# A change to a kernel

A Trainium2 kernel in raw Bass. Each change is traced through the code before it is run; then its result is given, and at the end why.

## The inputs

From the reference program:

~~~python
D_MODEL = 1024
BATCH = 1
SEQ = 512
DEPTH = 1
N_META = 16
SSM_WIDTH = 1024
SSM_GROUP = 16
SSM_GROUPS = SSM_WIDTH // SSM_GROUP
SSM_STATE = 64
DT_MIN = 1e-3
DT_MAX = 1e-1
HGRN_WIDTH = 1024
HGRN_HEAD_DIM = 128
HGRN_HEADS = HGRN_WIDTH // HGRN_HEAD_DIM
HGRN_CHUNK = 16
D_FF = 2816
CONV_WIDTH = 3
EPS = 1e-6
IN_COLS = SSM_WIDTH + 4 * HGRN_WIDTH + 2 * D_MODEL
GRID_W = 64
N_MEM = 256
HEAD_DIM = 64
NA_HEADS = 6
NA_WIDTH = NA_HEADS * HEAD_DIM
NA_WIN_ROWS = 8
NA_WIN_COLS = 16
RW_HEADS = 6
RW_WIDTH = RW_HEADS * HEAD_DIM
DECAY_LORA = 64
AAA_LORA = 64
GATE_LORA = 128
MEM_HEADS = 4
MEM_WIDTH = MEM_HEADS * HEAD_DIM
N_BRANCH = 3
N_EXPERTS = 16
EC_CAPACITY = 2
EXPERT_FF = 2 * D_MODEL
RMS_EPS = 1e-6
GN_EPS = 64e-5
IN_WIDTHS = (NA_WIDTH, NA_WIDTH, NA_WIDTH, RW_WIDTH, RW_WIDTH, RW_WIDTH, DECAY_LORA, AAA_LORA, GATE_LORA, MEM_WIDTH, D_MODEL, D_MODEL, D_MODEL)
D_IN = sum(IN_WIDTHS)
_drawn_inputs = setup_inputs
def setup_inputs(seed=0):
    out = dict(first_inputs(seed))
    for name, value in second_inputs(seed + 1).items():
        if name != "x":
            out[name + "_2"] = value
    return out
def setup_inputs(seed=0):
    import zlib
    import numpy as np
    out = dict(_drawn_inputs(seed))
    spreads = {}
    factors = {'ssm_lambda_re': 64.0,
     'ssm_b_re': 3.042,
     'ssm_b_im': 3.367,
     'ssm_c_re': 3.165,
     'ssm_c_im': 3.294,
     'hgrn_norm_g': 4.797,
     'ffn_norm_g': 2.764,
     'conv_b': 4.631,
     'norm_mix_g_2': 3.333,
     'norm_mem_g_2': 8.0,
     'na_rpb_2': 32.689,
     'rw_mu_w_2': 25.702,
     'rw_w2_2': 2.913,
     'rw_a0_2': 3.421,
     'rw_k_k_2': 55.52,
     'rw_k_a_2': 5.349,
     'rw_ln_g_2': 44.136,
     'rw_ln_b_2': 58.128,
     'norm_ffn_g_2': 11.905,
     'norm_final_g_2': 7.766}
    for name, (base, spread) in spreads.items():
        noise = np.random.default_rng([zlib.crc32(name.encode()), seed]).standard_normal(out[name].shape)
        drawn = base * np.exp(spread * noise) if base else spread * noise
        out[name] = jnp.asarray(drawn.astype(out[name].dtype))
    for name, factor in factors.items():
        out[name] = (out[name] * factor).astype(out[name].dtype)
    return out
~~~

## The kernel

This version passes the check below. Parts that the changes do not touch are left out, as marked.

~~~python
from contextlib import ExitStack
import itertools
import numpy as np
import concourse.bass as bass
from concourse import mybir
P = 128
ALU = mybir.AluOpType
ACT = mybir.ActivationFunctionType
F32 = mybir.dt.float32
X = mybir.AxisListType.X
D_MODEL = 1024
KT = D_MODEL // P
SEQ = 512
# ... lines 14 to 19 left out
def opener(nc, ctx, stage):
# ... lines 21 to 30 left out
    def sb(name, shape, dt=F32):
        return ctx.enter_context(nc.sbuf_tensor(f"{stage}_{name}", shape, dt))
    def ps(name, shape):
        return ctx.enter_context(nc.psum_tensor(f"{stage}_{name}", shape, F32))
    def sem(name):
        sems.append(nc.alloc_semaphore(f"{stage}_{name}", num=own[0] + len(sems)))
        return sems[-1]
# ... lines 38 to 40 left out
    nc.tensor.matmul(to, w_high, x_low, start=start, stop=False)
    nc.tensor.matmul(to, w_low, x_high, start=False, stop=False)
    return nc.tensor.matmul(to, w_high, x_high, start=False, stop=stop)
def project_chain(nc, stage, steps, out_dram, x_raw, x_high, x_low, gain, gain_dram, sq_sum, w_next, w_next_high, w_next_low,
# ... lines 45 to 51 left out
    slots = [(n, j) for n in range(len(steps)) for j in range(per_step)]
# ... lines 53 to 56 left out
    with ExitStack() as ctx:
        sb, ps, sem = opener(nc, ctx, stage)
# ... lines 59 to 102 left out
        with nc.Block() as block:
            @block.sync
            def _(sp):
                for g, (n, j) in enumerate(slots):
# ... lines 107 to 117 left out
                    if g == 2 * per_step:
                        sp.dma_start(gain[:], gain_dram).then_inc(gain_loaded, 16)
# ... lines 120 to 143 left out
            def _(act):
# ... lines 145 to 160 left out
                for g, (n, j) in enumerate(slots):
# ... lines 162 to 183 left out
                    if goes_to == "out":
# ... lines 185 to 189 left out
                        for k in range(nm * j, nm * j + nm):
                            nc.scalar.activation(x_high[:, k], res[:, k], ACT.Copy, scale=gain[:, k:k + 1]).then_inc(
# ... lines 192 to 201 left out
            def _(dve):
# ... lines 203 to 217 left out
                for g, (n, j) in enumerate(slots):
# ... lines 219 to 236 left out
                    elif epilogue == "gate_add":
                        nc.vector.tensor_tensor(flat(gate[:, s]), y_of(s), flat(gate[:, s]), ALU.mult).then_inc(gated, 1)
                        dve.wait_ge(gated, sum(steps[i][2] == "gate_add" for i, _ in slots[:g + 1]))
# ... lines 240 to 266 left out
def conv_gated_ffn(nc, stage, x_dram, x_high, x_low, sq_sum, w, w_high, w_low, w_up_dram, conv_w_dram, conv_b_dram, w_down_dram,
# ... lines 268 to 272 left out
    FT = w_up_dram.shape[0] // (2 * P)
# ... lines 274 to 276 left out
    items = FT + pieces
    with ExitStack() as ctx:
        sb, ps, sem = opener(nc, ctx, stage)
# ... lines 280 to 312 left out
        def loads_of(n):
            if n < FT:
                return 32 * (n // 2)
            return 32 * (FT // 2 - 1) + 16 * ((n - FT) // 2 + 1)
# ... lines 317 to 320 left out
        with nc.Block() as block:
# ... lines 322 to 381 left out
            def _(act):
                act.dma_start(conv_w[:], conv_w_dram).then_inc(conv_loaded, 16)
                act.dma_start(conv_b[:], conv_b_dram).then_inc(conv_loaded, 16)
                def split_w_high(n):
                    s = n % 2
                    if n >= 2:
                        act.wait_ge(w_loaded[s], loads_of(n))
# ... lines 389 to 503 left out
COLS = CHUNKS
def in_and_s5_weights(nc, stage, x_dram, gain_dram, w_dram, lam_dram, b_dram, c_dram, d_dram, eye_dram, ident_dram, ident,
# ... lines 506 to 508 left out
    with ExitStack() as ctx:
        sb, ps, sem = opener(nc, ctx, stage)
# ... lines 511 to 518 left out
        gain = sb("gain", [P, KT])
# ... lines 520 to 573 left out
        with nc.Block() as block:
            @block.sync
            def _(sp):
                sp.dma_start(gain[:], gain_dram).then_inc(gain_loaded, 16)
# ... lines 578 to 663 left out
            def _(act):
                def split_x_high(k):
                    act.wait_ge(x_loaded[k], 16)
                    nc.scalar.activation(x_high[:, k], x_raw[:, k], ACT.Copy, scale=gain[:, k:k + 1]).then_inc(
# ... lines 668 to 938 left out
def s5_tail(nc, stage, u_dram, ident, wbt, toep, ca, s_mag, table, out_dram):
    GROUPS = 8
    with ExitStack() as ctx:
        sb, ps, sem = opener(nc, ctx, stage)
        u = sb("u", [P, SSM_GROUPS, COLS])
        mags = sb("mags", [P, PAIRS, COLS])
        part = sb("part", [P, 2, 2, 4, COLS])
# ... lines 946 to 966 left out
        with nc.Block() as block:
# ... lines 968 to 1047 left out
            def _(dve):
# ... lines 1049 to 1054 left out
                for m in range(KT):
# ... lines 1056 to 1061 left out
                    for r in (RE, IM):
                        nc.vector.tensor_tensor(part[:, r], v, turns[r], ALU.mult).then_inc(part_ready, 1)
# ... lines 1064 to 1066 left out
                    nc.vector.tensor_tensor(turned_in[:, RE], part[:, RE, RE], part[:, IM, IM], ALU.add).then_inc(turned_ready, 1)
                    nc.vector.tensor_tensor(turned_in[:, IM], part[:, RE, IM], part[:, IM, RE], ALU.subtract).then_inc(
# ... lines 1069 to 1078 left out
                    for r in (RE, IM):
                        nc.vector.tensor_tensor(part[:, r], scanned[:], turns[r], ALU.mult).then_inc(back_ready, 1)
# ... lines 1081 to 1090 left out
def hgrn2(nc, stage, p_dram, lb_dram, gain_dram, ident_dram, mask_dram, out_dram, x_high, x_low, x_scale, w_dram, gates_dram):
# ... lines 1092 to 1096 left out
    RING = 3 * per_tile
# ... lines 1098 to 1101 left out
    with ExitStack() as ctx:
        sb, ps, sem = opener(nc, ctx, stage)
# ... lines 1104 to 1116 left out
        before = sb("before", [P, 2, HCHUNKS])
# ... lines 1118 to 1121 left out
        gain = sb("gain", [P, 1])
        ident = sb("ident", [P, P])
# ... lines 1124 to 1204 left out
        with nc.Block() as block:
# ... lines 1206 to 1364 left out
            def _(dve):
# ... lines 1366 to 1416 left out
                def chain(n):
# ... lines 1418 to 1425 left out
                    for j in range(per_tile):
# ... lines 1427 to 1429 left out
                        if c == 0:
                            nc.vector.tensor_copy(states[:, g % RING], kv).then_inc(state_ready, 1)
# ... lines 1432 to 1502 left out
            def _(pe):
                def turn(n):
# ... lines 1505 to 1511 left out
                    nc.tensor.transpose(bank[0:m, 0, P:2 * P], v[:, h, span(i)], ident[:]).then_inc(turn_made, 1)
# ... lines 1513 to 1556 left out
                def turn_back(n):
# ... lines 1558 to 1561 left out
                    nc.tensor.transpose(bank[:, 1, 0:m], o_scaled[0:m, n % 2], ident[0:m, 0:m]).then_inc(back_made, 1)
# ... lines 1563 to 1609 left out
RING = 4
AHEAD = 3
def attentions(nc, stage, na_dram, mem_q_dram, mem_kv_dram, bias_dram, ident_dram, y_rw, w_dram, x_high, x_low, w, w_high, w_low):
# ... lines 1613 to 1620 left out
    with ExitStack() as ctx:
        sb, ps, sem = opener(nc, ctx, stage)
# ... lines 1623 to 1628 left out
        ident = sb("ident", [P, P])
# ... lines 1630 to 1633 left out
        weights = sb("weights", [P, 2, 2, P])
# ... lines 1635 to 1671 left out
        with nc.Block() as block:
            @block.sync
            def _(sp):
                sp.dma_start(v["na"][:], na_dram[2 * NA_WIDTH:].rearrange("(c p) t -> p c t", p=P)).then_inc(v_loaded, 16)
                sp.dma_start(ident[:], ident_dram).then_inc(ident_loaded, 16)
# ... lines 1677 to 1688 left out
            def _(pe):
                def turn_values(j):
                    kind, t, part = v_tiles[j]
# ... lines 1692 to 1758 left out
            def _(dve):
# ... lines 1760 to 1764 left out
                def soften(n):
                    kind, c, t = pairs[n]
                    dve.wait_ge(scores_made, n + 1)
                    if n >= RING:
                        dve.wait_ge(p_turn_made, n - RING + 1)
                    raw = bank[:, 2 * (n % 2):2 * (n % 2) + 2, 0:KEYS]
                    if kind == "na":
                        if t == 0:
                            dve.wait_ge(bias_loaded[c], 16)
                        nc.vector.scalar_tensor_tensor(s[:, n % RING], raw, HEAD_DIM ** -0.5, bias[:, 2 * c:2 * c + 2, t],
                                                       ALU.mult, ALU.add).then_inc(scores_ready, 1)
                    else:
                        nc.vector.tensor_scalar(s[:, n % RING], raw, HEAD_DIM ** -0.5, None, ALU.mult).then_inc(scores_ready, 1)
                    dve.wait_ge(scores_ready, n + 1)
                    nc.vector.tensor_reduce(low[:, n], s[:, n % RING], X, ALU.max, negate=True).then_inc(low_ready, 1)
                def weigh(n):
# ... lines 1781 to 1787 left out
                    for e in range(2):
                        nc.vector.tensor_scalar(weights[:, n % 2, e], ident[:], inverse[:, n, e:e + 1], None, ALU.mult).then_inc(
# ... lines 1790 to 1828 left out
            def _(act):
                for dst, part in ((q["na"], 0), (k["na"], 1)):
                    act.dma_start(dst[:], na_dram[part * NA_WIDTH:(part + 1) * NA_WIDTH].rearrange(
# ... lines 1832 to 1836 left out
                for j, (kind, t, part) in enumerate(v_tiles):
                    act.wait_ge(v_turn_made, j + 1)
                    nc.scalar.copy(v_tok[:, j, 0:CT[kind] * P], bank[:, 6 + j % 2, 0:CT[kind] * P]).then_inc(v_turn_ready, 1)
                def exponentials(n):
                    act.wait_ge(low_ready, n + 1)
                    for e in range(2):
                        nc.scalar.activation(s[:, n % RING, e], s[:, n % RING, e], ACT.Exp, bias=low[:, n, e:e + 1],
# ... lines 1844 to 1901 left out
FRONT_TILES = (3 * NA_WIDTH + 3 * RW_WIDTH + 2 * P + MEM_WIDTH + 3 * D_MODEL) // P
# ... lines 1903 to 1906 left out
def front(nc, stage, h_dram, gains_dram, w_dram, par_dram, mu_l_dram, lora_dram, ident_dram, x_high, x_low, scale, ident, ar, bh,
          kh, v, bonus, ends, lat_g, x_dram, p_dram):
    K, T = D_MODEL, SEQ
    N = RW_X * T
    tiles = FRONT_UPTO
    with ExitStack() as ctx:
        sb, ps, sem = opener(nc, ctx, stage)
# ... lines 1914 to 2010 left out
        with nc.Block() as block:
            @block.sync
            def _(sp):
                sp.dma_start(gains[:], gains_dram).then_inc(gains_loaded, 16)
                for n in range(tiles):
# ... lines 2016 to 2019 left out
                    if n == 1:
                        for dst, src in ((par, par_dram), (mu_l, mu_l_dram), (lora, lora_dram)):
                            sp.dma_start(dst[:], src).then_inc(par_loaded, 16)
                        sp.dma_start(ident[:], ident_dram).then_inc(ident_loaded, 16)
# ... lines 2024 to 2205 left out
            def _(dve):
# ... lines 2207 to 2263 left out
                def mix(to, j, mu, d, parts, mixed):
                    dve.wait_ge(parts, RW_X * (d + 1))
# ... lines 2266 to 2391 left out
def rwkv7(nc, stage, ar, bh, kh, v, bonus, ends, lat_g, ident, par_dram, g2_dram, masks_dram, eyes_dram, x_high, x_low, scale,
# ... lines 2393 to 2399 left out
    with ExitStack() as ctx:
        sb, ps, sem = opener(nc, ctx, stage)
# ... lines 2402 to 2485 left out
        out_made = sem("out_made")
# ... lines 2487 to 2499 left out
        def place(s, d):
# ... lines 2501 to 2522 left out
        with nc.Block() as block:
# ... lines 2524 to 2539 left out
            def _(act):
# ... lines 2541 to 2556 left out
                def memory(i):
# ... lines 2558 to 2567 left out
                    if i == 12:
                        act.wait_ge(consts_ready, 6)
                        act.wait_ge(mem_sum_made, 1)
                        nc.scalar.activation(mem_scale[:], bank[:, 0, 0:TM], ACT.Ln, bias=eps[:, 1:2], scale=1.0 / D_MODEL).then_inc(
# ... lines 2572 to 2585 left out
                def parts(g):
# ... lines 2587 to 2608 left out
                for g in range(G):
# ... lines 2610 to 2612 left out
                    if g >= 1:
                        parts(g - 1)
# ... lines 2615 to 2634 left out
                parts(G - 1)
# ... lines 2636 to 2659 left out
            def _(pe):
# ... lines 2661 to 2684 left out
                def turn(g, x):
# ... lines 2686 to 2694 left out
                    for j, a in enumerate((bh[:, d, x, at], kh[:, d, x, at], v[:, d, x, at], ar[:, d, x, 0, at])):
                        last = nc.tensor.transpose(bank[:, TURN_BANK[x], j * P:(j + 1) * P], a, ident[:])
# ... lines 2697 to 2836 left out
                for s in range(1, RSTEPS):
                    for d in range(2):
                        chunk, j, at = place(s, d)
# ... lines 2840 to 2868 left out
            def _(dve):
# ... lines 2870 to 3002 left out
                def rest(s, d):
                    _, j, at = place(s, d)
# ... lines 3005 to 3036 left out
                for x in range(RW_X):
                    dve.wait_ge(var_rooted, x + 1)
                    nc.vector.tensor_tensor(y[:, x], y[:, x], sq[:, x], ALU.mult).then_inc(tail, 1)
                    dve.wait_ge(tail, count + 2 * x + 1)
                    nc.vector.scalar_tensor_tensor(y[:, x], y[:, x], par[:, LN_G, x:x + 1], bonus[:, x], ALU.mult,
                                                   ALU.add).then_inc(tail, 1)
                    dve.wait_ge(tail, count + 2 * x + 2)
                    dve.wait_ge(gate_made, x + 1)
# ... lines 3045 to 3051 stand in the diff
    first_k = [sum(BRANCH_K[:b]) for b in range(3)]
    tiles = 2 * KT
    with ExitStack() as ctx:
        sb, ps, sem = opener(nc, ctx, stage)
        m_high = sb("m_high", [P, KT, T], F32R)
# ... lines 3057 to 3062 left out
        gain = sb("gain", [P, KT])
# ... lines 3064 to 3078 left out
        acc_ready = sem("acc_ready")
        squared = sem("squared")
        sq_added = sem("sq_added")
        xg_ready = sem("xg_ready")
        one_ready = sem("one_ready")
        routed = sem("routed")
# ... lines 3085 to 3091 stand in the diff
            @block.sync
            def _(sp):
                for g in range(tiles):
                    if g >= 3:
                        sp.wait_ge(w_ready, g - 2)
                    if g >= 2:
# ... lines 3098 to 3103 left out
                    if g == 2:
                        sp.dma_start(gain[:], gain_dram).then_inc(small_loaded, 16)
                        sp.dma_start(router[:], router_dram).then_inc(small_loaded, 16)
                    if 0 <= g - KT + 2 < KT:
                        m = g - KT + 2
                        sp.dma_start(acc[:, m], xv[:, m]).then_inc(acc_loaded[m], 16)
# ... lines 3110 to 3118 stand in the diff
                    if g >= 1:
                        pe.wait_ge(w_ready, g)
                    if g >= 2:
                        pe.wait_ge(gated_ready, g - 1)
                    for k, b in enumerate(branch_of):
                        done = three_passes(nc, bank[:, 3 * (g % 2) + b], w_high[:, g % 2, k], w_low[:, g % 2, k], x_high[:, k],
# ... lines 3125 to 3138 left out
                def route(m):
                    pe.wait_ge(xg_ready, m + 1)
                    at = P // ROUTER_GROUPS * (m % ROUTER_GROUPS)
                    last = nc.tensor.matmul(bank[at:at + P // ROUTER_GROUPS, 6], router[:, m], xg[:, m], start=(m < ROUTER_GROUPS),
# ... lines 3143 to 3158 left out
            def _(act):
# ... lines 3160 to 3175 left out
                for g in range(KT, tiles):
# ... lines 3177 to 3182 left out
                    nc.scalar.activation(sq[:, m % 2], acc[:, m], ACT.Square).then_inc(squared, 1)
                    nc.scalar.activation(xg[:, m], acc[:, m], ACT.Copy, scale=gain[:, m:m + 1]).then_inc(xg_ready, 1)
                act.wait_ge(routed, KT)
                nc.scalar.copy(router_parts[:], bank[:, 6]).then_inc(parts_ready, 1)
            @block.vector
            def _(dve):
# ... lines 3189 to 3216 left out
                for g in range(KT, tiles):
# ... lines 3218 to 3230 left out
                    nc.vector.tensor_tensor(acc[:, m], bank[:, 3 * (g % 2)], acc[:, m], ALU.add).then_inc(acc_ready, 1)
                dve.wait_ge(squared, KT)
                dve.wait_ge(sq_added, KT - 1)
                nc.vector.tensor_tensor(sq_sum[:], sq_sum[:], sq[:, (KT - 1) % 2], ALU.add).then_inc(sq_added, 1)
                dve.wait_ge(sums_made, 1)
                nc.vector.tensor_copy(square_sums[:], bank[:, 7, 0:TT]).then_inc(parts_ready, 1)
# ... lines 3237 to 3243 stand in the diff
    HALF = 512
    FC = EXPERT_FF // HALF
    FT = HALF // P
    RING = 7
    BATCH = 4
    BATCHES = EXPERTS // BATCH
    CHUNKS_ALL = EXPERTS * FC
    WIDE = BATCH * CAPACITY
    GROUP = P // 4
    with ExitStack() as ctx:
        sb, ps, sem = opener(nc, ctx, stage)
        ring = ctx.enter_context(nc.sbuf_tensor(f"{stage}_ring", [P, RING, FT * D_MODEL], F32, align_bytes=1024))
        z_high = sb("z_high", [P, TT, D_MODEL], F32R)
# ... lines 3257 to 3263 stand in the diff
        token_scale = sb("token_scale", [P, TT])
        eps = sb("eps", [P, 1])
        logits = sb("logits", [P, TT, EXPERTS])
        high = sb("high", [P, TT])
        affinity = sb("affinity", [P, TT, EXPERTS])
# ... lines 3269 to 3274 stand in the diff
        xe = xg[:].rearrange("p k t -> p (k t)").rearrange("p (b k n) -> p b k n", b=2, k=KT)
        sq = ring[:, 0].rearrange("p (k t) -> p k t", k=KT)
        scale = ring[:, 1, 0:T]
        sums = ring[:, 2, 0:T]
        left, chosen, ones = sg[0:EXPERTS, 0], sg[0:EXPERTS, 1], router_parts[0:EXPERTS, :]
# ... lines 3280 to 3283 left out
        slot_loaded = [sem(f"slot_loaded{s}") for s in range(RING)]
# ... lines 3285 to 3303 left out
        out_made = sem("out_made")
# ... lines 3305 to 3316 left out
            return 0 if e == EXPERTS - 1 and q % 2 else 5
        parts = (gate_dram, up_dram, down_dram)
        items = []
        for n in range(CHUNKS_ALL + 1):
            if n < CHUNKS_ALL:
# ... lines 3322 to 3349 stand in the diff
                sp.wait_ge(stored, 16 * KT)
            @block.tensor
            def _(pe):
                for t in range(TT):
                    last = nc.tensor.matmul(bank[:, 0, t * EXPERTS:(t + 1) * EXPERTS], router_parts[:, t * P:(t + 1) * P], select[:],
                                            start=True, stop=True)
                last.then_inc(logits_made, 1)
                def turn_tokens(n):
# ... lines 3358 to 3360 left out
                    for j in range(4):
                        last = nc.tensor.transpose(bank[:, 2 + n % 4, j * P:(j + 1) * P],
                                                   xg[:, 4 * h + j, t * P:(t + 1) * P], ident[:])
# ... lines 3364 to 3367 left out
                for t in range(TT):
                    last = nc.tensor.transpose(bank[0:EXPERTS, 1, t * P:(t + 1) * P], affinity[:, t], ident[:])
# ... lines 3370 to 3373 left out
                for t in range(TT):
                    last = nc.tensor.transpose(bank[:, 0, t * EXPERTS:(t + 1) * EXPERTS], chosen[:, t * P:(t + 1) * P],
                                               ident[0:EXPERTS, 0:EXPERTS])
                last.then_inc(place_turned, 1)
                pe.wait_ge(z_tok_ready, 2 * TT)
                def gather(b, v):
                    to = 4 + v if b == 0 else 7
                    if b >= 1:
                        pe.wait_ge(scatter_ready, BATCH * (b - 1) + v + 1)
                    for j in range(2):
                        k = 2 * v + j
                        for t in range(TT):
                            if k == 0 and t % 2 == 0:
                                pe.wait_ge(hot_ready, 2 * b + t // 2 + 1)
                            for part in (z_low, z_high):
                                last = nc.tensor.matmul(bank[:, to, j * WIDE:(j + 1) * WIDE], part[:, t, k * P:(k + 1) * P],
                                                        hot_r[b % 2][:, t],
                                                        start=(t == 0 and part is z_low),
                                                        stop=(t == TT - 1 and part is z_high))
                    last.then_inc(xe_made, 1)
                def hidden(n, half):
                    e, s = n // FC, n % 2
                    if half == 0:
                        if n % (BATCH * FC) == 0:
                            pe.wait_ge(xe_ready, BATCH * (e // BATCH + 1))
# ... lines 3399 to 3412 stand in the diff
                def turn(n):
                    s = n % 2
                    pe.wait_ge(act_ready, n + 1)
                    if n >= 2:
                        pe.wait_ge(act_t_ready, n - 1)
                    for j in range(FT):
                        at = s * FT * CAPACITY + j * CAPACITY
                        last = nc.tensor.transpose(bank[:, 2, at:at + CAPACITY], sg[0:CAPACITY, s, j * P:(j + 1) * P],
                                                   ident[0:CAPACITY, 0:CAPACITY])
# ... lines 3422 to 3437 stand in the diff
                    pe.wait_ge(weighted, e + 1)
                    if e >= 1:
                        pe.wait_ge(xe_ready, min(BATCH * BATCHES, BATCH + e))
                        pe.wait_ge(scatter_ready, e)
                    for t in range(TT):
                        last = nc.tensor.transpose(bank[:, 7, t * P:(t + 1) * P],
                                                   hot_aff[:, e % 2, t].rearrange("p h s -> p (h s)"), ident[:])
                    last.then_inc(scatter_made, 1)
                def combine(e, q):
# ... lines 3447 to 3454 left out
                    for h in range(2):
                        last = nc.tensor.matmul(bank[:, part_bank(e, q) + h], ye[64 * h:64 * h + 64, e % 2, q * P:(q + 1) * P],
                                                scatter[64 * h:64 * h + 64, e % 2, :], start=True, stop=True)
                    last.then_inc(part_made, 1)
                for v in range(BATCH):
                    gather(0, v)
                pe.wait_ge(xe_ready, BATCH)
                for n in range(CHUNKS_ALL + 1):
                    e, c = n // FC, n % FC
                    if n < CHUNKS_ALL:
# ... lines 3465 to 3467 left out
                    if n < CHUNKS_ALL:
# ... lines 3469 to 3471 left out
                    if n < CHUNKS_ALL and c == 2:
                        turn_scatter(e)
                    if n < CHUNKS_ALL and c == 3 and e // BATCH + 1 < BATCHES:
                        gather(e // BATCH + 1, e % BATCH)
# ... lines 3476 to 3493 left out
            def _(act):
# ... lines 3495 to 3500 left out
                nc.scalar.activation(token_scale[:], square_sums[:], ACT.Ln, bias=eps[:, 0:1], scale=1.0 / D_MODEL).then_inc(scale_log, 1)
# ... lines 3502 to 3512 left out
                def take(b, v):
                    act.wait_ge(xe_made, BATCH * b + v + 1)
                    nc.scalar.copy(xe[:, b % 2, 2 * v:2 * v + 2], bank[:, 4 + v if b == 0 else 7].rearrange(
                        "p (k n) -> p k n", k=2)).then_inc(xe_ready, 1)
                def silu(n):
# ... lines 3518 to 3520 left out
                    nc.scalar.activation(sg[0:CAPACITY, n % 2], bank[0:CAPACITY, n % 2], ACT.Silu).then_inc(silu_ready, 1)
                def turned(n):
                    s = n % 2
                    act.wait_ge(act_turned, n + 1)
                    if n >= 2:
                        act.wait_ge(out_made, n - 1)
                    nc.scalar.copy(act_t[:, s].rearrange("p j n -> p (j n)"),
                                   bank[:, 2, s * FT * CAPACITY:(s + 1) * FT * CAPACITY]).then_inc(act_t_ready, 1)
                def turned_scatter(e):
# ... lines 3530 to 3532 left out
                    nc.scalar.copy(scatter[:, e % 2], bank[:, 7]).then_inc(scatter_ready, 1)
                for v in range(BATCH):
                    take(0, v)
                for n in range(CHUNKS_ALL + 1):
# ... lines 3537 to 3539 left out
                    if n < CHUNKS_ALL:
                        silu(n)
                    if n < CHUNKS_ALL and c == 2:
                        turned_scatter(e)
                    if n < CHUNKS_ALL and c == 3 and e // BATCH + 1 < BATCHES:
                        take(e // BATCH + 1, e % BATCH)
                act.wait_ge(out_made, CHUNKS_ALL)
                for j, m in enumerate(order_of):
                    act.wait_ge(part_added, 2 * FT * (EXPERTS - 1) + j + 1)
                    nc.scalar.activation(sq[:, m], acc[:, m], ACT.Square).then_inc(squared, 1)
# ... lines 3550 to 3552 left out
                nc.scalar.activation(scale, bank[:, 4], ACT.Ln, bias=eps[:, 0:1], scale=1.0 / D_MODEL).then_inc(final_log, 1)
# ... lines 3554 to 3567 left out
            def _(dve):
# ... lines 3569 to 3588 left out
                for r in range(CAPACITY // 8):
# ... lines 3590 to 3599 left out
                def one_hot(b):
                    if b >= 2:
                        dve.wait_ge(xe_made, BATCH * (b - 1))
                    grid = [P, 2, BATCH, CAPACITY]
                    for t in range(0, TT, 2):
                        nc.vector.tensor_tensor(hot_r[b % 2][:, t:t + 2].rearrange("p t (e s) -> p t e s", e=BATCH),
                                                slots[:].unsqueeze(1).unsqueeze(1).broadcast_to(grid),
                                                place_tok[:, t:t + 2, BATCH * b:BATCH * b + BATCH].unsqueeze(3).broadcast_to(grid),
                                                ALU.is_equal).then_inc(hot_ready, 1)
                def weigh(e):
                    b = e // BATCH
# ... lines 3611 to 3613 left out
                    grid = [P, TT, 2, CAPACITY]
                    nc.vector.tensor_tensor(hot_aff[:, e % 2], hot[b % 2][:, :, e % BATCH].unsqueeze(2).broadcast_to(grid),
                                            affinity[:, :, e].unsqueeze(2).unsqueeze(3).broadcast_to(grid),
                                            ALU.mult).then_inc(weighted, 1)
                def product(n):
                    s = n % 2
                    dve.wait_ge(silu_ready, n + 1)
                    nc.vector.tensor_tensor(sg[0:CAPACITY, s], sg[0:CAPACITY, s], bank[64:64 + CAPACITY, s],
                                            ALU.mult).then_inc(act_ready, 1)
                def add(e, q):
                    dve.wait_ge(part_made, FT * e + q + 1)
                    if e >= 1:
                        dve.wait_ge(part_added, 2 * (FT * (e - 1) + q + 1))
                    for h in range(2):
                        nc.vector.tensor_tensor(acc[:, FT * h + q], acc[:, FT * h + q], bank[:, part_bank(e, q) + h], ALU.add).then_inc(
                            part_added, 1)
                one_hot(0)
                for n in range(CHUNKS_ALL + 1):
# ... lines 3632 to 3640 stand in the diff
                    if c == 0 and e >= 1:
                        dve.wait_ge(out_made, FC * e)
                        if e >= 3:
                            dve.wait_ge(part_made, FT * (e - 2))
                        nc.vector.tensor_copy(ye[:, (e - 1) % 2], bank[:, 3 + (e - 1) % 2]).then_inc(y_ready, 1)
                    if n >= FC + 1:
# ... lines 3647 to 3650 left out
                for m in order_of:
                    nc.vector.scalar_tensor_tensor(acc[:, m], acc[:, m], gain[:, m:m + 1], scale, ALU.mult,
# ... lines 3653 to 3655 left out
MOE_PLACES = MOE_AFFINITY + 2 * (CAPACITY // 8) + 3
D_FF = 2816
def two_blocks(nc, d, out_dram):
# ... lines 3659 to 3661 left out
    p = scratch("p", 4 * D_MODEL, LEN)
    p_gates = scratch("p_gates", 2 * D_MODEL, KEPT)
    u = scratch("u", D_MODEL, LEN)
    ya_raw = scratch("ya_raw", D_MODEL, LEN)
    yb = scratch("yb", D_MODEL, LEN)
    h1 = scratch("h1", D_MODEL, KEPT)
    h2 = scratch("h2", D_MODEL, SEQ)
    with ExitStack() as keep:
# ... lines 3670 to 3673 left out
        ident = s5_only.enter_context(nc.sbuf_tensor("s5_ident", [P, P], F32))
# ... lines 3675 to 3679 left out
        in_and_s5_weights(nc, "in", d["h"], d["mix_norm_g"], d["w_in"], d["ssm_lam"], d["ssm_b"], d["ssm_c"], d["ssm_d"],
                          d["ssm_eye"], d["ident"], ident, wbt, toep, ca, s_mag, table, x_high, x_low, x_scale, p, u)
        s5_tail(nc, "s5", u, ident, wbt, toep, ca, s_mag, table, ya_raw)
        s5_only.close()
        hgrn2(nc, "hgrn", p, d["hgrn_lb"], d["hgrn_norm_g"], d["ident"], d["hgrn_mask"], yb, x_high, x_low, x_scale,
              d["w_in"][5 * D_MODEL:7 * D_MODEL], p_gates)
    with ExitStack() as keep:
# ... lines 3687 to 3689 left out
        gain = keep.enter_context(nc.sbuf_tensor("ffn_gain", [P, KT], F32))
        w = keep.enter_context(nc.sbuf_tensor("ffn_w", [P, 2, 2, KT, P], F32))
        place = -(-nc.sbuf_base // 32) * 32
        w_high = keep.enter_context(nc.sbuf_tensor("ffn_w_high", [P, 2, 2, KT, P], F32R))
        w_low = keep.enter_context(nc.sbuf_tensor("ffn_w_low", [P, 2, 2, KT, P], F32R))
        x_raw = nc.alloc_sbuf_tensor_at("merge_x_raw", [P, KT, KEPT], F32, offset=place)
# ... lines 3696 to 3698 left out
        project_chain(nc, "merge", [(ya_kept, d["ssm_w_glu"], "glu", ya_kept, "x"),
                                    (None, d["w_ssm_proj"], "gate", p_gates[0:D_MODEL], "merged"),
                                    (yb_kept, d["w_hgrn_proj"], "gate_add", p_gates[D_MODEL:2 * D_MODEL], "x"),
                                    (None, d["w_out"], "add", h_kept, "out")], h1, x_raw, x_high, x_low, gain, d["ffn_norm_g"], sq_sum,
                      w, w_high, w_low, first_weights)
        conv_gated_ffn(nc, "ffn", h1, x_high, x_low, sq_sum, w, w_high, w_low, d["w_up"], d["conv_w"], d["conv_b"], d["w_down"], h2)
    x = scratch("x", D_MODEL, SEQ)
    widths = [3 * NA_WIDTH, MEM_WIDTH, 3 * D_MODEL]
# ... lines 3707 to 3711 left out
    with late, ExitStack() as keep:
        bonus = keep.enter_context(nc.sbuf_tensor("rw_bonus", [P, RW_X, SEQ], F32))
        with ExitStack() as recurrent:
            def kept(name, *shape, dt=F32):
                return recurrent.enter_context(nc.sbuf_tensor(f"rw_{name}", [P, *shape], dt))
# ... lines 3717 to 3719 left out
            ident = kept("ident", P)
# ... lines 3721 to 3726 left out
            front(nc, "front", h2, d["gains_2"], d["w_in_2"], d["rw_par"], d["rw_mu_l"], d["rw_lora"], d["ident"], x_high, x_low, scale,
                  ident, ar, bh, kh, v, bonus, ends, lat_g, x, p2)
            rwkv7(nc, "rw", ar, bh, kh, v, bonus, ends, lat_g, ident, d["rw_par"], d["rw_g2_2"], d["rw_masks"], d["rw_eyes"], x_high,
# ... lines 3730 to 3735 left out
        attentions(nc, "att", p_na, q_mem, kv, d["na_bias"], d["ident"], bonus, d["w_merge_2"], x_high, x_low, w, w_high, w_low)
        def kept_late(name, shape):
            return late.enter_context(nc.sbuf_tensor(name, shape, F32, side="right"))
        acc = kept_late("acc", [P, KT, SEQ])
        xg = kept_late("xg", [P, KT, SEQ])
        router_parts = kept_late("router_parts", [P, SEQ])
        square_sums = kept_late("square_sums", [P, SEQ // P])
        select = kept_late("select", [P, EXPERTS])
        ident = kept_late("ident", [P, P])
# ... lines 3745 to 3758 stand in the diff
    return np.ascontiguousarray(a.reshape(-1, P).T)
def by_state(a):
    a = a.reshape(PAIRS, 2, SSM_STATE, *a.shape[2:])
    return np.moveaxis(a, 0, 2).reshape(P, PAIRS, *a.shape[3:])
def laid_out(v):
# ... lines 3764 to 3769 left out
    d["w_in"] = v["w_in"][0].reshape(KT, P, IN_TILES + GATE_TILES, P).transpose(2, 1, 0, 3).reshape(-1, D_MODEL)
    d["gains_2"] = np.stack([d.pop("final_norm_g"), d.pop("norm_mix_g_2")], 1)
    widths = (3 * NA_WIDTH, RW_WIDTH, RW_WIDTH, RW_WIDTH, P, P, MEM_WIDTH, 3 * D_MODEL)
# ... lines 3773 to 3776 left out
    d["w_in_2"] = w.reshape(KT, P, FRONT_TILES + MEM_TILES, P).transpose(2, 1, 0, 3).reshape(-1, D_MODEL)
# ... lines 3778 to 3784 left out
    d["w_merge_2"] = np.concatenate([a.reshape(KT, P, KT, P).transpose(2, 1, 0, 3).reshape(-1, D_MODEL)
                                     for a in (w, v["w_out_2"][0])], 0)
    d["router_2"] = np.zeros((P, KT, P // ROUTER_GROUPS), np.float32)
    d["router_2"][:, :, 0:EXPERTS] = v["w_router_2"][0].reshape(KT, P, EXPERTS).transpose(1, 0, 2)
    d["select"] = np.tile(np.eye(P // ROUTER_GROUPS, EXPERTS, dtype=np.float32), (ROUTER_GROUPS, 1))
    for name in ("w_exp_gate_2", "w_exp_up_2"):
        d[name] = v[name][0].reshape(EXPERTS, KT, P, 4, 512).transpose(0, 3, 2, 1, 4).reshape(-1, 4096)
    d["w_exp_down_2"] = v["w_exp_down_2"][0].reshape(EXPERTS, 4, 4, P, D_MODEL).transpose(0, 1, 3, 2, 4).reshape(-1, 4096)
# ... lines 3793 to 3815 left out
    d["ident"] = np.eye(P, dtype=f32)
    d["rw_eyes"] = np.concatenate([np.tile(np.eye(n, dtype=f32), (P // n, 1)) for n in (HEAD_DIM, RCHUNK)], 1)
    d["slots"] = np.broadcast_to(np.arange(1, CAPACITY + 1, dtype=f32), (P, CAPACITY))
# ... lines 3819 to 3825 left out
    return {name: np.ascontiguousarray(a) for name, a in d.items()}
def kernel(**inputs):
    import concourse.bacc as bacc
    from concourse.bass_utils import run_bass_kernel_spmd
    arrays = laid_out({name: np.asarray(a) for name, a in inputs.items()})
    nc = bacc.Bacc("TRN2", target_bir_lowering=False, num_devices=1)
    ins = {name: nc.dram_tensor(f"in_{name}", a.shape, mybir.dt.from_np(a.dtype), kind="ExternalInput").ap()
           for name, a in arrays.items()}
    out = nc.dram_tensor("out", (D_MODEL, SEQ), F32, kind="ExternalOutput").ap()
    two_blocks(nc, ins, out)
    r = run_bass_kernel_spmd(nc, [{f"in_{name}": a for name, a in arrays.items()}], core_ids=[0])
    return np.ascontiguousarray(r.results[0]["out"].T).reshape(1, SEQ, D_MODEL)
~~~

## The check

Each version is built for the chip and then run in the instruction-level simulator with its race detector on. The run must end, and the outputs must be finite and agree with the reference within bounds. A version can fail by a data race, a semaphore race, a deadlock, NaN or inf, wrong values, a read of memory that it has not written, or a refusal by the build. The simulator fills memory that was never written with NaN and refuses most reads of bytes that still belong to an earlier tile.

## Change 1, to the kernel above

~~~diff
--- before.py
+++ after.py
@@ -3045,7 +3045,7 @@
                     nc.vector.tensor_tensor(bonus[:, x], y[:, x], bank[:, GATE_BANK[x]], ALU.mult).then_inc(out_made, 1)
 ROUTER_GROUPS = 4
 def merge_and_router(nc, stage, x_high, x_low, w, w_high, w_low, gate_dram, x_dram, w_dram, gain_dram, router_dram, constants,
-                     acc, xg, router_parts, square_sums, first_gate, first_gate_dram):
+                     acc, xg, router_parts, square_sums, first_down, first_down_dram):
     T = SEQ
     TT = T // P
     branch_of = [b for b, kt in enumerate(BRANCH_K) for _ in range(kt)]
@@ -3085,7 +3085,7 @@
         sums_made = sem("sums_made")
         parts_ready = sem("parts_ready")
         constants_loaded = sem("constants_loaded")
-        first_gate_loaded = sem("first_gate_loaded")
+        first_down_loaded = sem("first_down_loaded")
         gv = gate_dram.rearrange("(b m p) t -> m p b t", b=3, p=P)
         xv = x_dram.rearrange("(m p) t -> p m t", p=P)
         with nc.Block() as block:
@@ -3110,9 +3110,9 @@
                     if g == KT:
                         for dst, src in constants:
                             sp.dma_start(dst, src).then_inc(constants_loaded, 16)
-                sp.dma_start(first_gate, first_gate_dram).then_inc(first_gate_loaded, 16)
+                sp.dma_start(first_down, first_down_dram).then_inc(first_down_loaded, 16)
                 sp.wait_ge(constants_loaded, 16 * len(constants))
-                sp.wait_ge(first_gate_loaded, 16)
+                sp.wait_ge(first_down_loaded, 16)
             @block.tensor
             def _(pe):
                 def branch_tile(g):
@@ -3237,7 +3237,7 @@
 EXPERTS = 16
 CAPACITY = 2 * SEQ // EXPERTS
 EXPERT_FF = 2 * D_MODEL
-def expert_ffn(nc, stage, acc, xg, router_parts, square_sums, select, ident, slots, gain, late_parts, first_gate, gate_dram, up_dram,
+def expert_ffn(nc, stage, acc, xg, router_parts, square_sums, select, ident, slots, gain, late_parts, first_down, gate_dram, up_dram,
                down_dram, out_dram):
     T = SEQ
     TT = T // P
@@ -3257,7 +3257,7 @@
         z_place = -(-nc.sbuf_base // 32) * 32
         z_low = sb("z_low", [P, TT, D_MODEL], F32R)
         z_raw = nc.alloc_sbuf_tensor_at(f"{stage}_z_raw", [P, TT, D_MODEL], F32, offset=z_place)
-        scatter, hot_aff, act_t, ye, hot_odd = late_parts
+        scatter, hot_aff, ye, hot_odd = late_parts
         hot_even = sb("hot_even", [P, TT, BATCH * CAPACITY], F32R)
         hot_r = [hot_even, hot_odd]
         hot = [part[:].bitcast(F32).rearrange("p t (e s) -> p t e s", e=BATCH) for part in hot_r]
@@ -3269,6 +3269,7 @@
         place_tok = sb("place_tok", [P, TT, EXPERTS])
         best = sb("best", [EXPERTS, 8])
         sg = sb("sg", [P, 2, HALF])
+        act_t = sb("act_t", [P, 2, FT, CAPACITY])
         all_ones = sb("all_ones", [P, P])
         group_rows = sb("group_rows", [P, P])
         bank = ps("bank", [P, 8, 512])
@@ -3322,28 +3323,24 @@
                 items += [(n, 0), (n, 1)]
             if n >= 1:
                 items += [(n - 1, 2)]
+        items.remove((0, 2))
         place = {item: i for i, item in enumerate(items)}
         def slot_of(n, part):
-            return (place[n, part] - 1) % RING
+            return place[n, part] % RING
         def loads_of(n, part):
-            return 16 * ((place[n, part] - 1) // RING + 1)
-        def weights_of(n, part):
-            return first_gate[:] if place[n, part] == 0 else ring[:, slot_of(n, part)]
+            return 16 * (place[n, part] // RING + 1)
         order_of = [m for q in range(FT) for m in (q, FT + q)]
         with nc.Block() as block:
             @block.sync
             def _(sp):
                 for i, (n, part) in enumerate(items):
-                    if i == 0:
-                        continue
-                    if i - RING >= 1:
+                    if i >= RING:
                         used, used_part = items[i - RING]
                         if used_part == 2:
                             sp.wait_ge(out_made, used + 1)
                         else:
                             sp.wait_ge(hidden_made, used + 1)
-                    slot = slot_of(n, part)
-                    sp.dma_start(ring[:, slot], parts[part][n * P:(n + 1) * P, :]).then_inc(slot_loaded[slot], 16)
+                    sp.dma_start(ring[:, i % RING], parts[part][n * P:(n + 1) * P, :]).then_inc(slot_loaded[i % RING], 16)
                 for j, m in enumerate(order_of):
                     sp.wait_ge(scaled, j + 1)
                     sp.dma_start(out_dram[m * P:(m + 1) * P, :], acc[:, m]).then_inc(stored, 16)
@@ -3399,14 +3396,13 @@
                         if n >= 2:
                             pe.wait_ge(act_ready, n - 1)
                         for g in range(2):
-                            if place[n, g] >= 1:
-                                pe.wait_ge(slot_loaded[slot_of(n, g)], loads_of(n, g))
+                            pe.wait_ge(slot_loaded[slot_of(n, g)], loads_of(n, g))
                     at = (e % BATCH) * CAPACITY
                     for k in range(4 * half, 4 * half + 4):
                         for g in range(2):
                             last = nc.tensor.matmul(bank[64 * g:64 * g + 64, s],
                                                     xe[:, (e // BATCH) % 2, k, at:at + CAPACITY],
-                                                    weights_of(n, g)[:, k * HALF:(k + 1) * HALF],
+                                                    ring[:, slot_of(n, g), k * HALF:(k + 1) * HALF],
                                                     start=(k == 0), stop=(k == KT - 1))
                     if half == 1:
                         last.then_inc(hidden_made, 1)
@@ -3422,16 +3418,17 @@
                     last.then_inc(act_turned, 1)
                 def output(n):
                     e, c, s = n // FC, n % FC, n % 2
-                    slot = slot_of(n, 2)
+                    weights = first_down[:] if n == 0 else ring[:, slot_of(n, 2)]
                     pe.wait_ge(act_t_ready, n + 1)
-                    pe.wait_ge(slot_loaded[slot], loads_of(n, 2))
+                    if n >= 1:
+                        pe.wait_ge(slot_loaded[slot_of(n, 2)], loads_of(n, 2))
                     if c == 0 and e >= 2:
                         pe.wait_ge(y_ready, e - 1)
                     for j in range(FT):
                         for h in range(2):
                             at = j * D_MODEL + h * HALF
                             last = nc.tensor.matmul(bank[64 * h:64 * h + 64, 3 + e % 2], act_t[:, s, j],
-                                                    ring[:, slot, at:at + HALF],
+                                                    weights[:, at:at + HALF],
                                                     start=(c == 0 and j == 0), stop=(c == FC - 1 and j == FT - 1))
                     last.then_inc(out_made, 1)
                 def turn_scatter(e):
@@ -3632,9 +3629,11 @@
                     e, c = n // FC, n % FC
                     if n < CHUNKS_ALL:
                         product(n)
-                    if n == 0:
+                    if n == 1:
+                        dve.wait_ge(out_made, 1)
                         weigh(0)
-                    if n < CHUNKS_ALL and c == 0 and e % BATCH == 0 and e // BATCH + 1 < BATCHES:
+                        one_hot(1)
+                    if 1 <= n < CHUNKS_ALL and c == 0 and e % BATCH == 0 and e // BATCH + 1 < BATCHES:
                         one_hot(e // BATCH + 1)
                     if c == 3 and e + 1 < EXPERTS:
                         weigh(e + 1)
@@ -3745,14 +3744,15 @@
         slots = kept_late("slots", [P, CAPACITY])
         gain = kept_late("final_gain", [P, KT])
         late_parts = [kept_late("scatter", [P, 2, SEQ]), kept_late("hot_aff", [P, 2, SEQ // P, 2, CAPACITY]),
-                      kept_late("act_t", [P, 2, 4, CAPACITY]), kept_late("ye", [P, 2, 512]),
+                      kept_late("ye", [P, 2, 512]),
                       late.enter_context(nc.sbuf_tensor("hot_odd", [P, SEQ // P, 4 * CAPACITY], mybir.dt.float32r, side="right"))]
-        first_gate = nc.alloc_sbuf_tensor_at("first_gate", [P, 4 * D_MODEL], F32, offset=nc.sbuf_top + 32 - nc.sbuf_top % 32)
+        first_place = -(-nc.sbuf_top // 32) * 32
+        first_down = nc.alloc_sbuf_tensor_at("first_down", [P, 4 * D_MODEL], F32, offset=first_place)
         constants = ((select[:], d["select"]), (ident[:], d["ident"]), (slots[:], d["slots"]), (gain[:], d["norm_final_g_2"]))
         merge_and_router(nc, "merge_2", x_high, x_low, w, w_high, w_low, g_all, x, d["w_merge_2"], d["norm_ffn_g_2"],
-                         d["router_2"], constants, acc, xg, router_parts, square_sums, first_gate[:], d["w_exp_gate_2"][0:P, :])
+                         d["router_2"], constants, acc, xg, router_parts, square_sums, first_down[:], d["w_exp_down_2"][0:P, :])
         keep.close()
-        expert_ffn(nc, "moe", acc, xg, router_parts, square_sums, select, ident, slots, gain, late_parts, first_gate,
+        expert_ffn(nc, "moe", acc, xg, router_parts, square_sums, select, ident, slots, gain, late_parts, first_down,
                    d["w_exp_gate_2"], d["w_exp_up_2"],
                    d["w_exp_down_2"], out_dram)
 def by_partition(a):
~~~

### Trace

1. The hunks in order.
- `merge_and_router`: the prefetch becomes `first_down` with semaphore `first_down_loaded`.
- `expert_ffn`: `act_t` leaves `late_parts` and becomes `sb("act_t", [P, 2, FT, CAPACITY])`.
- Items: `items.remove((0, 2))`; `slot_of` and `loads_of` lose their `- 1`; `weights_of` goes; the SP loop loads every item and waits from `i >= RING`.
- `hidden`: always waits and reads `ring`.
- `output`: n = 0 reads `first_down` without a slot wait.
- DVE: `weigh(0)` and `one_hot(1)` move to n == 1 behind `out_made` 1; the old `one_hot` test gains `1 <=`.
- `two_blocks`: placement changes from `sbuf_top + 32 - sbuf_top % 32` to the round-up of `sbuf_top`; the source is `w_exp_down_2[0:P, :]`.

2. Merge prefetch. The DMA moves [128, 4096] F32, and `laid_out` shapes the down weights to rows of 4096, expert and chunk outermost, so rows 0 to 127 are item (0, 2). SP waits `first_down_loaded` 16, the full increment of one DMA, before the block ends. The later block does not need to wait again: the passing `first_gate` used this same hand-over, and here SP itself has seen the complete landing inside its block.

3. What does `first_down` cover? Right-side tensors stack downwards, so the last allocated is lowest. From `sbuf_top` upwards: `hot_odd` 4*256*4 = 4096 bytes, `ye` 2*512*4 = 4096, `hot_aff` 2*4*2*64*4 = 4096, `scatter` 2*512*4 = 4096. The sum is 16384, and `first_down` is 4096*4 = 16384. With an aligned top the range ends exactly below `final_gain`. An unaligned top would spill up to 31 bytes into `gain`. The lines `place = -(-nc.sbuf_base // 32) * 32` and `z_place` imitate an allocator that starts tensors on 32-byte addresses. The top is the start address of `hot_odd`, so it is a multiple of 32, and the four sizes are multiples of 32. No spill is shown.

4. Does anything write those 16 KiB before `output(0)` has read them?
- `hot_odd`: `one_hot(1)` now follows `dve.wait_ge(out_made, 1)`. `one_hot(0)` writes `hot_even`, ordinary space.
- `hot_aff`: `weigh(0)` stands behind the same wait.
- `ye`: the copy runs at c == 0 and e >= 1, first at n = 4, after `out_made` 4.
- `scatter`: `turned_scatter(0)` runs at n = 2 and needs the transposes of `turn_scatter(0)`, which need `weighted` 1, given by `weigh(0)`.
- `act_t`: `turned(0)` writes it before `output(0)`, so an overlap would destroy weights. It now lives in left space, outside the range.

The increment of `out_made` sits on the last matmul of `output(0)`, and the Trainium skill's TensorE page says matmuls complete in program order. So value 1 means all eight matmuls have read `first_down`. The range is closed against its printed writers. The old range also held the low bytes of `scatter`, all of `hot_aff` and `hot_odd`, and was read at `hidden(0)`.

5. `act_t` in its new place. The right side loses 2*4*64*4 = 2048 bytes and the left side of `expert_ffn` gains 2048, so that stage's total is unchanged; the merge stage gets 2048 bytes freer. Writer: ACT copies all FT*CAPACITY columns of half s. Reader: `output(n)` after `act_t_ready` n+1. Reuse: `turned(n)` waits `out_made` n-1, so `act_t[:, 0]` at n = 2 waits for 1. That is the needed read.

6. The item list. Before removal: (0,0),(0,1),(1,0),(1,1),(0,2),(2,0),(2,1),(1,2),... After: 0 (0,0), 1 (0,1), 2 (1,0), 3 (1,1), 4 (2,0), 5 (2,1), 6 (1,2), 7 (3,0), 8 (3,1), 9 (2,2), 10 (4,0), 11 (4,1), 12 (3,2), 13 (5,0). For n >= 2, (n,0) is 3n-2, (n,1) is 3n-1 and (n-1,2) is 3n. The total is 64*3 - 1 = 191. `place` is built after the removal, so it agrees with `enumerate(items)`. No printed line asks for `place[0, 2]`: `slot_of(n, 2)` in `output` is evaluated only for n != 0 by the conditional, and its wait is under `n >= 1`.

7. Slots by hand. (0,0): slot 0, wait 16. (0,1): slot 1, wait 16. (1,2): place 6, slot 6, wait 16. (3,0): place 7, slot 0, wait 32; SP first waits `hidden_made` 1, the last read of slot 0. Item 13 goes to slot 6 behind `out_made` 2, the use of (1,2). A middle trip, n = 20: (20,0) place 58, slot 2, predecessor 51 = (16,2), `out_made` 17. The last, (63,2): place 192-2 = 190 by position, since 3*64 = 192 would assume (64,0) and (64,1), which do not exist; slot 190 % 7 = 1, predecessor 183 = (60,2), `out_made` 61. Each slot has its own semaphore and a new load starts only after PE consumed the previous one, so increments of two loads cannot meet one wait.

8. Can the SP order block PE? For n from 5 to 63, (n,0) needs `out_made` n-3, (n,1) needs `hidden_made` n-1, (n-1,2) needs the hidden pass of n-2. All are finished by trip n-2 of PE. No cycle.

9. Can the new DVE wait block? At n = 0 DVE runs only `product(0)`, giving `act_ready` 1. At n = 1, `product(1)` needs silu 2, from `hidden(1)`, and then DVE waits for `output(0)`. That needs `act_t_ready` 1, from `turn(0)` and `turned(0)`, resting on `act_ready` 1. Nothing in `output(0)` needs `act_ready` 2 or `weighted`. The call lines 3465 to 3471 are left out, but `turn_scatter` first appears at c == 2, and `hidden(2)` waits only `act_ready` 1. `gather(1, 0)` at n = 3 waits `hot_ready` 3, issued at DVE n = 1.

10. `one_hot` count. Old trips: e = 0, 4, 8 give b = 1, 2, 3. New: n = 1 gives 1, n = 16 gives 2, n = 32 gives 3. `weigh(0)` still precedes `one_hot(1)`, so `hot_ready` and `weighted` count as before. `weigh(4)` at n = 15 finds `hot_odd` written.

11. The aliases `sq`, `scale`, `sums` on ring slots 0 to 2. ACT squares into `sq` after `out_made` 64; by then every load has been awaited and read. The move of (0,1), (1,0) and (1,1) by one slot does not matter there.

12. Operands of `output(0)`: `act_t[:, s, j]` and `first_down[:, at:at+512]`, both F32 in SBUF, all 128 partitions; the largest `at` + 512 is 3*1024 + 512 + 512 = 4096. Legal and in bounds.

13. Weighing. The riskiest new access is the late read of `first_down` over `hot_odd` and `hot_aff`; `dve.wait_ge(out_made, 1)` closes it, with `act_t` moved away. A residual risk lies in the alignment of `sbuf_top` and in the unprinted call lines. The forecast is that the version passes.

Verdict before the run: it passes the check (chance of passing: 88 in 100).

### Result

The version passed the check.

## Why change 1 passed

A near version read memory that it had not written, or went out of bounds:

~~~text
RuntimeError: Attempt to read data for sbuf tensor final_gain (id: 184) accessed memory that's potentially conflicting with
  - first_down_22001 (line 3749, 
~~~

From that version to this one:

~~~diff
--- before.py
+++ after.py
@@ -3747,5 +3747,6 @@
                       kept_late("ye", [P, 2, 512]),
                       late.enter_context(nc.sbuf_tensor("hot_odd", [P, SEQ // P, 4 * CAPACITY], mybir.dt.float32r, side="right"))]
-        first_down = nc.alloc_sbuf_tensor_at("first_down", [P, 4 * D_MODEL], F32, offset=nc.sbuf_top + 32 - nc.sbuf_top % 32)
+        first_place = -(-nc.sbuf_top // 32) * 32
+        first_down = nc.alloc_sbuf_tensor_at("first_down", [P, 4 * D_MODEL], F32, offset=first_place)
         constants = ((select[:], d["select"]), (ident[:], d["ident"]), (slots[:], d["slots"]), (gain[:], d["norm_final_g_2"]))
         merge_and_router(nc, "merge_2", x_high, x_low, w, w_high, w_low, g_all, x, d["w_merge_2"], d["norm_ffn_g_2"],
~~~

The narrow place is the top edge of `first_down`. It holds 4096 × 4 = 16384 bytes. Without `act_t` (2 × 4 × 64 × 4 = 2048), the late tensors below `final_gain` also sum to 16384: `hot_odd`, `ye`, `hot_aff`, `scatter`, 4096 each. No slack is left. `first_place = -(-nc.sbuf_top // 32) * 32` adds nothing to an aligned top, so the range ends where `final_gain` begins.

The near version used `offset=nc.sbuf_top + 32 - nc.sbuf_top % 32`, which adds 32 to an aligned top. Its end moved 32 bytes up, onto `final_gain` (8 floats, 32 bytes). The message names that pair. For an unaligned top both formulas agree, so the differing results imply a multiple of 32. In the kernel before the change the extra 32 was harmless: `act_t` left 2048 bytes of room, and the end fell inside `scatter`.

The time overlap is closed too. DVE runs `dve.wait_ge(out_made, 1)` before `weigh(0)` and `one_hot(1)`, and `act_t` has left the range. The increment is on the last matmul of `output(0)`; the Trainium skill's TensorE page says matmuls complete in program order. The deciding rule, that overlapping placed tensors may not be read as each other's, comes from the message; the byte sums come from the code.

On a chip. No chip run of this version is shown, and a pass in the simulator leaves that open.

The trace in hindsight. The forecast was right, and step 3 decided it: 16384 against 16384, with rounding up of an aligned top. Step 4 has one false remark on the old range, "all of `hot_aff` and `hot_odd`": with an aligned top the old formula began 32 bytes in, so it missed the first 32 bytes of `hot_odd`. It also held `ye` and the 2048 bytes of `act_t`, which that remark leaves out. Nothing in the verdict hangs on this. Step 3 inferred the alignment from neighbouring code; the two runs settle it. Step 9 rested partly on the left-out call lines of the PE loop. The place arithmetic in steps 6 to 8 recounts correctly.

To carry over. When a tensor placed by hand over others loses one of the tensors beneath it, add the remaining bytes up to the next live tensor, and evaluate the rounding formula at an already aligned address.
